# Interleaving the first two projection tiles per layer, with an earlier start for the weight loads and splits

A Trainium2 kernel in raw Bass, reviewed for correctness before it was run.

## The reference

~~~python
import jax, jax.numpy as jnp
from jax import lax
import numpy as np
D_MODEL = 1024
BATCH = 1
SEQ = 512
DEPTH = 2
HEAD_DIM = 64
N_HEADS_SB = 4
N_HEADS_FOX = 4
DIL_PATTERNS = ((128, 1), (512, 4), (2048, 16))
N_HEADS_PER_DIL = 4
N_HEADS_DIL = N_HEADS_PER_DIL * len(DIL_PATTERNS)
N_HEADS_MEM = 4
N_MEM = 256
N_BRANCH = 4
Q_BLOCK = 128
ROPE_THETA = 10000.0
EPS = 1e-6
NEG_BIG = -1e4
W_SB = N_HEADS_SB * HEAD_DIM
W_FOX = N_HEADS_FOX * HEAD_DIM
W_DILQKV = N_HEADS_DIL * HEAD_DIM
W_DIL = N_HEADS_PER_DIL * HEAD_DIM
W_MEM = N_HEADS_MEM * HEAD_DIM
IN_SPLITS = (W_SB,) * 4 + (W_FOX,) * 4 + (N_HEADS_FOX,) + (W_DILQKV,) * 3 + (W_DIL, W_MEM, W_MEM, N_BRANCH * D_MODEL)
D_IN = 4 * W_SB + 4 * W_FOX + N_HEADS_FOX + 3 * W_DILQKV + W_DIL + 2 * W_MEM + N_BRANCH * D_MODEL
kernel_name = 'hybrid_sb_fox_dilated_mem_gated'
F32 = jnp.float32
def rms_norm(x, g):
    x32 = x.astype(F32)
    y = x32 * lax.rsqrt(jnp.mean(x32 * x32, axis=-1, keepdims=True) + EPS)
    return (y * g.astype(F32)).astype(x.dtype)
def heads(t, n):
    return t.reshape(t.shape[:-1] + (n, HEAD_DIM))
def rope(x):
    S = x.shape[1]
    half = HEAD_DIM // 2
    inv = ROPE_THETA ** (-jnp.arange(half, dtype=F32) / half)
    ang = jnp.arange(S, dtype=F32)[:, None] * inv[None, :]
    cos = jnp.cos(ang)[None, :, None, :]
    sin = jnp.sin(ang)[None, :, None, :]
    x32 = x.astype(F32)
    x1, x2 = x32[..., :half], x32[..., half:]
    return jnp.concatenate([x1 * cos - x2 * sin, x2 * cos + x1 * sin], axis=-1).astype(x.dtype)
def stick_breaking_attention(q, k, v):
    B, S, H, _ = q.shape
    q = q * HEAD_DIM ** -0.5
    nb = S // Q_BLOCK
    outs = []
    for i in range(nb):
        n = i + 1
        qb = q[:, i * Q_BLOCK:(i + 1) * Q_BLOCK]
        kb, vb = k[:, :n * Q_BLOCK], v[:, :n * Q_BLOCK]
        z = jnp.einsum('bqhd,bkhd->bhqk', qb, kb, preferred_element_type=F32)
        qpos = i * Q_BLOCK + jnp.arange(Q_BLOCK)
        valid = jnp.arange(n * Q_BLOCK)[None, :] < qpos[:, None]
        z = jnp.where(valid, z, NEG_BIG).reshape(B, H, Q_BLOCK, n, Q_BLOCK)
        log_keep = jax.nn.log_sigmoid(-z)
        r_local = lax.cumsum(log_keep, axis=4, reverse=True)
        totals = r_local[..., 0]
        r_later = lax.cumsum(totals, axis=3, reverse=True) - totals
        a = jnp.exp(z + r_local + r_later[..., None]).reshape(B, H, Q_BLOCK, n * Q_BLOCK)
        outs.append(jnp.einsum('bhqk,bkhd->bqhd', a.astype(v.dtype), vb))
    return jnp.concatenate(outs, axis=1)
def forgetting_attention(q, k, v, log_f):
    B, S, H, _ = q.shape
    q = q * HEAD_DIM ** -0.5
    nb = S // Q_BLOCK
    Fk = jnp.transpose(lax.cumsum(log_f, axis=1), (0, 2, 1))[:, :, None, :]
    outs = []
    for i in range(nb):
        n = i + 1
        qb = q[:, i * Q_BLOCK:(i + 1) * Q_BLOCK]
        kb, vb = k[:, :n * Q_BLOCK], v[:, :n * Q_BLOCK]
        s = jnp.einsum('bqhd,bkhd->bhqk', qb, kb, preferred_element_type=F32) - Fk[..., :n * Q_BLOCK]
        qpos = i * Q_BLOCK + jnp.arange(Q_BLOCK)
        valid = jnp.arange(n * Q_BLOCK)[None, :] <= qpos[:, None]
        p = jax.nn.softmax(jnp.where(valid, s, -jnp.inf), axis=-1)
        outs.append(jnp.einsum('bhqk,bkhd->bqhd', p.astype(v.dtype), vb))
    return jnp.concatenate(outs, axis=1)
def dilated_window_attention(q, k, v, window, dilation):
    B, S, H, _ = q.shape
    scale = HEAD_DIM ** -0.5
    n_back = window // dilation
    L = S // dilation
    nb = -(-L // Q_BLOCK)
    Lp = nb * Q_BLOCK
    Bd = B * dilation
    def strided(t):
        t = t.reshape(B, L, dilation, H, HEAD_DIM).transpose(0, 2, 1, 3, 4)
        return t.reshape(Bd, L, H, HEAD_DIM)
    def band(t):
        t = jnp.pad(strided(t), ((0, 0), (Q_BLOCK, Lp - L), (0, 0), (0, 0)))
        t = t.reshape(Bd, nb + 1, Q_BLOCK, H, HEAD_DIM)
        return jnp.concatenate([t[:, :-1], t[:, 1:]], axis=2)
    qs = jnp.pad(strided(q), ((0, 0), (0, Lp - L), (0, 0), (0, 0))).reshape(Bd, nb, Q_BLOCK, H, HEAD_DIM)
    kb, vb = band(k), band(v)
    s = jnp.einsum('bnqhd,bnkhd->bnhqk', qs, kb, preferred_element_type=F32) * scale
    i = jnp.arange(Q_BLOCK)[:, None]
    c = jnp.arange(2 * Q_BLOCK)[None, :]
    dist = i + Q_BLOCK - c
    u_key = (jnp.arange(nb) * Q_BLOCK - Q_BLOCK)[:, None, None] + c[None]
    valid = (dist >= 0) & (dist <= n_back) & (u_key >= 0)
    s = jnp.where(valid[None, :, None], s, -jnp.inf)
    m = jnp.max(s, axis=-1, keepdims=True)
    p = jnp.exp(s - m)
    denom = jnp.sum(p, axis=-1, keepdims=True)
    o = jnp.einsum('bnhqk,bnkhd->bnqhd', (p / denom).astype(v.dtype), vb)
    lse = (m + jnp.log(denom))[..., 0]
    def unstrided(t):
        t = t[:, :L].reshape((B, dilation, L) + t.shape[2:])
        return jnp.swapaxes(t, 1, 2).reshape((B, S) + t.shape[3:])
    o = unstrided(o.reshape(Bd, Lp, H, HEAD_DIM))
    lse = unstrided(jnp.swapaxes(lse, 2, 3).reshape(Bd, Lp, H))
    return o, lse
def dilated_mixture(q, k, v):
    outs, lses = [], []
    for g, (window, dilation) in enumerate(DIL_PATTERNS):
        sl = slice(g * N_HEADS_PER_DIL, (g + 1) * N_HEADS_PER_DIL)
        o, lse = dilated_window_attention(q[:, :, sl], k[:, :, sl], v[:, :, sl], window, dilation)
        outs.append(o)
        lses.append(lse)
    w = jax.nn.softmax(jnp.stack(lses), axis=0)
    o = jnp.sum(w[..., None] * jnp.stack(outs).astype(F32), axis=0)
    return o.astype(q.dtype)
def memory_cross_attention(q, km, vm):
    s = jnp.einsum('bqhd,bmhd->bhqm', q, km, preferred_element_type=F32) * HEAD_DIM ** -0.5
    p = jax.nn.softmax(s, axis=-1)
    return jnp.einsum('bhqm,bmhd->bqhd', p.astype(vm.dtype), vm)
def hybrid_layer(x, mem, ln_g, mem_ln_g, qk_g, w_in, b_forget, w_mem_kv,
                 w_br_sb, w_br_fox, w_br_dil, w_br_mem, w_out):
    B, S, _ = x.shape
    h = rms_norm(x, ln_g)
    u = jnp.einsum('bsd,de->bse', h, w_in)
    split_idx = np.cumsum(IN_SPLITS)[:-1].tolist()
    (q_sb, k_sb, v_sb, z_sb, q_fx, k_fx, v_fx, z_fx, f_fx,
     q_dl, k_dl, v_dl, z_dl, q_mm, z_mm, gate_logits) = jnp.split(u, split_idx, axis=-1)
    o_sb = stick_breaking_attention(heads(q_sb, N_HEADS_SB), heads(k_sb, N_HEADS_SB),
                                    heads(v_sb, N_HEADS_SB)).reshape(B, S, W_SB)
    log_f = jax.nn.log_sigmoid((f_fx + b_forget).astype(F32))
    o_fx = forgetting_attention(rms_norm(heads(q_fx, N_HEADS_FOX), qk_g[0]),
                                rms_norm(heads(k_fx, N_HEADS_FOX), qk_g[1]),
                                heads(v_fx, N_HEADS_FOX), log_f).reshape(B, S, W_FOX)
    o_dl = dilated_mixture(rope(rms_norm(heads(q_dl, N_HEADS_DIL), qk_g[2])),
                           rope(rms_norm(heads(k_dl, N_HEADS_DIL), qk_g[3])),
                           heads(v_dl, N_HEADS_DIL)).reshape(B, S, W_DIL)
    mkv = jnp.einsum('bmd,de->bme', rms_norm(mem, mem_ln_g), w_mem_kv)
    km, vm = jnp.split(mkv, 2, axis=-1)
    o_mm = memory_cross_attention(rms_norm(heads(q_mm, N_HEADS_MEM), qk_g[4]),
                                  rms_norm(heads(km, N_HEADS_MEM), qk_g[5]),
                                  heads(vm, N_HEADS_MEM)).reshape(B, S, W_MEM)
    y_sb = jnp.einsum('bsc,cd->bsd', o_sb * jax.nn.silu(z_sb), w_br_sb)
    y_fx = jnp.einsum('bsc,cd->bsd', o_fx * jax.nn.silu(z_fx), w_br_fox)
    y_dl = jnp.einsum('bsc,cd->bsd', o_dl * jax.nn.silu(z_dl), w_br_dil)
    y_mm = jnp.einsum('bsc,cd->bsd', o_mm * jax.nn.silu(z_mm), w_br_mem)
    g = jax.nn.sigmoid(gate_logits.astype(F32)).astype(x.dtype).reshape(B, S, N_BRANCH, D_MODEL)
    merged = g[:, :, 0] * y_sb + g[:, :, 1] * y_fx + g[:, :, 2] * y_dl + g[:, :, 3] * y_mm
    return x + jnp.einsum('bsd,de->bse', merged, w_out)
def setup_inputs(seed: int = 0) -> dict:
    key = jax.random.key(seed)
    ks = jax.random.split(key, 13)
    def nrm(k, shape, fan_in):
        return jax.random.normal(k, shape, F32) * fan_in ** -0.5
    return {
        'x': jax.random.normal(ks[0], (BATCH, SEQ, D_MODEL), F32),
        'mem': jax.random.normal(ks[1], (BATCH, N_MEM, D_MODEL), F32),
        'ln_gain': 1.0 + 0.02 * jax.random.normal(ks[2], (DEPTH, D_MODEL), F32),
        'mem_ln_gain': 1.0 + 0.02 * jax.random.normal(ks[3], (DEPTH, D_MODEL), F32),
        'qk_gain': 1.0 + 0.02 * jax.random.normal(ks[4], (DEPTH, 6, HEAD_DIM), F32),
        'w_in': nrm(ks[5], (DEPTH, D_MODEL, D_IN), D_MODEL),
        'b_forget': jax.random.uniform(ks[6], (DEPTH, N_HEADS_FOX), F32, 2.0, 6.0),
        'w_mem_kv': nrm(ks[7], (DEPTH, D_MODEL, 2 * W_MEM), D_MODEL),
        'w_br_sb': nrm(ks[8], (DEPTH, W_SB, D_MODEL), W_SB),
        'w_br_fox': nrm(ks[9], (DEPTH, W_FOX, D_MODEL), W_FOX),
        'w_br_dil': nrm(ks[10], (DEPTH, W_DIL, D_MODEL), W_DIL),
        'w_br_mem': nrm(ks[11], (DEPTH, W_MEM, D_MODEL), W_MEM),
        'w_out': nrm(ks[12], (DEPTH, D_MODEL, D_MODEL), D_MODEL),
    }
def reference(x, mem, ln_gain, mem_ln_gain, qk_gain, w_in, b_forget, w_mem_kv,
              w_br_sb, w_br_fox, w_br_dil, w_br_mem, w_out):
    for l in range(DEPTH):
        x = hybrid_layer(x, mem, ln_gain[l], mem_ln_gain[l], qk_gain[l], w_in[l], b_forget[l],
                         w_mem_kv[l], w_br_sb[l], w_br_fox[l], w_br_dil[l], w_br_mem[l], w_out[l])
    return x
_drawn_inputs = setup_inputs
def setup_inputs(seed=0):
    import zlib
    import numpy as np
    out = dict(_drawn_inputs(seed))
    spreads = {}
    factors = {'ln_gain': 5.208, 'mem_ln_gain': 8.0, 'qk_gain': 8.0}
    for name, (base, spread) in spreads.items():
        noise = np.random.default_rng([zlib.crc32(name.encode()), seed]).standard_normal(out[name].shape)
        drawn = base * np.exp(spread * noise) if base else spread * noise
        out[name] = __import__('jax').numpy.asarray(drawn.astype(out[name].dtype))
    for name, factor in factors.items():
        out[name] = (out[name] * factor).astype(out[name].dtype)
    return out
~~~

## The kernel before

This version passed the check below.

Parts that the change does not touch are left out, as marked.

~~~python
from contextlib import ExitStack
import concourse.bass as bass
import numpy as np
from concourse import mybir
P = 128
D = 1024
S = 512
MEM = 256
DEPTH = 2
KT = D // P
HALF = KT // 2
TT = S // P
HD = 64
NH = 4
NG = 3
STRIDE = 4
ROPE_THETA = 10000.0
EPS = 1e-6
NEG = -1e30
EXP_CAP = 1e19
F_LOW = 32
BY_CLASS = 64
RAW_SLOTS = 4
SPLIT_SLOTS = 4
EARLY = SPLIT_SLOTS - 1
P_SLOTS = 3
ROOM_AT_END = 4
ROOM = 5
CONST_LOADS = 4 + 2 * DEPTH
F32 = mybir.dt.float32
F32R = mybir.dt.float32r
ALU = mybir.AluOpType
ACT = mybir.ActivationFunctionType
AX = mybir.AxisListType
DIL, SB, MM, FOX = "dil", "sb", "mem", "fox"
BRANCHES = (DIL, SB, MM, FOX)
W = NH * HD
COLS = {
# ... lines 39 to 44 left out
D_IN = GATE0 + 4 * D
GATE_ORDER = {SB: 0, FOX: 1, DIL: 2, MM: 3}
GAIN = {(FOX, "q"): 0, (FOX, "k"): 1, (DIL, "q"): 2, (DIL, "k"): 3, (MM, "q"): 4, (MM, "k"): 5}
OUT_BANK = (0, 1, 2, 0)
DIL_CHUNKS = 4
BLOCKS = {MM: (((0, 0, 2), (1, 2 * P, 2)), ((2, 0, 2), (3, 2 * P, 2))),
          FOX: (((3, 0, 4),), ((2, 0, 3), (0, 3 * P, 1)), ((1, 0, 2),))}
class Tile:
    def __init__(self, kind, branch, idx):
        self.kind, self.branch, self.idx = kind, branch, idx
        self.items = []
        self.n = 0
        self.width = MEM if kind in ("mk", "mv") else S
    @property
    def normed(self):
        return self.kind == "mk" or (self.kind in "qk" and self.branch != SB)
    @property
    def rope(self):
        return self.kind in "qk" and self.branch == DIL
    @property
    def raw(self):
        return self.kind not in ("g", "y", "o")
    @property
    def of_h(self):
        return self.kind not in ("mk", "mv", "y", "o")
def plan_layer():
    steps, tiles, stream = [], [], []
    def add(kind, *args):
        steps.append((kind, *args))
    def source(t):
        if t.kind in ("mk", "mv"):
            return [("kv", h, (t.idx + 2 * (t.kind == "mv")) * P) for h in range(2)]
        if t.kind == "g":
            return [("in", h, GATE0 + GATE_ORDER[t.branch] * D + t.idx * P) for h in range(2)]
        if t.kind == "y":
            return [(t.branch, 0, t.idx * P)]
        if t.kind == "o":
            return [("out", h, t.idx * P) for h in range(2)]
        return [("in", h, COLS[t.branch][t.kind] + t.idx * P) for h in range(2)]
    def source_tiles(item):
        return 2 if stream[item][0] in BRANCHES else HALF
    def new(kind, branch=None, idx=0):
        t = Tile(kind, branch, idx)
        t.n = len(tiles)
        for s in source(t):
            t.items.append(len(stream))
            stream.append(s)
        tiles.append(t)
        return t
    def row_scores(p):
        return [[("row", DIL, 2 * p + e, c + i) for i in range(2) for e in range(2)] for c in range(0, DIL_CHUNKS, 2)]
    def room():
        return [("room",)]
    def stick_breaking():
        order = [(p, j) for p in range(2) for j in reversed(range(TT))]
        def both(kind, s):
            return [(kind, *order[s], e) for e in range(2)]
        split = []
        for s in range(len(order) + 2):
            if s < len(order):
                yield both("sb_z", s) + both("sb_soft", s)
            if s == 0:
                yield room()
            if s >= 2:
                if s == len(order) + 1:
                    yield from [room()] * 2
                yield both("sb_pv", s - 2) + ([("pair", SB, order[s - 2][0])] if order[s - 2][1] == 0 else [])
                if order[s - 2][1] == 0:
                    split = [("og", SB, order[s - 2][0])]
            if 1 <= s <= len(order):
                yield from ([step] for step in both("sb_sum", s - 1))
            if s < len(order):
                yield both("sb_plus", s)
                yield split + room()
                split = []
                yield from [room()] * (TT - 1 - order[s][1])
        yield split
    def dilated():
        b = DIL
        order = [(p, c) for p in range(2) for c in range(DIL_CHUNKS)]
        later = []
        for s in range(len(order) + 1):
            unit = []
            if s < len(order):
                p, c = order[s]
                unit += [("col", b, 2 * p + e, c) for e in range(2)]
            for e in range(2):
                for _ in range(min(2, len(later)) if e else 0):
                    yield [later.pop(0)]
                if s >= 1:
                    p, c = order[s - 1]
                    h = 2 * p + e
                    unit.append(("pv", b, h, c))
                yield unit
                unit = []
                if s == 0 and e == 0:
                    yield from [room()] * 2
                if s == 0 or c < DIL_CHUNKS - 1:
                    continue
                yield [("fin", b, h)]
                later += [("inv", b, h), ("room",), ("fin2", b, h)]
                if e:
                    later += [("pair", b, p), ("og", b, p)]
        yield from ([step] for step in later)
    def by_rows():
        order = [(b, p, i) for b in (MM, FOX) for p in range(2) for i in range(len(BLOCKS[b]))]
        def both(kind, s):
            return [(kind, *order[s], e) for e in range(2)]
        split = []
        for s in range(len(order) + 1):
            yield (both("rs", s) if s < len(order) else []) + (both("rt", s - 1) if s else [])
            if s < len(order):
                yield both("rd", s)
            if s == 1:
                yield from [room()] * 2
            if s:
                b, p, i = order[s - 1]
                last = i == len(BLOCKS[b]) - 1
                yield both("rv", s - 1) + split + ([("pair", b, p)] if last else [])
                split = [("og", b, p)] if last else []
        yield split
    waiting = {2: [], 3: [], 4: [], 5: []}
    def dense(group, others=(), lag=1):
        others = list(others)
        weight = sum(map(len, others))
        places = sum(source_tiles(n) for t in group for n in t.items)
        done = given = 0
        order = [(t, h, i) for t in group for h, item in enumerate(t.items) for i in range(source_tiles(item))]
        for t, h, i in order:
            item = t.items[h]
            if i == 0:
                add("split", item + SPLIT_SLOTS - 1)
            add("mm", t, h, i)
            done += 1
            while given * places < weight * done:
                unit = others.pop(0)
                steps.extend(unit)
                given += len(unit)
            if i < source_tiles(item) - 1:
                continue
            if h == 0:
                if waiting[2] and waiting[2][-1].normed:
                    add("low", waiting[2][-1])
                for r in waiting[5]:
                    add("post5", r)
                waiting[5] = []
                while waiting[2] and len(waiting[2]) >= max(lag, 1 + waiting[2][0].normed) and not (waiting[3] and waiting[3][-1].rope and waiting[2][0].rope):
                    waiting[3].append(waiting[2].pop(0))
                    add("post2", waiting[3][-1])
            if h == len(t.items) - 1:
                add("post1", t)
                for r in waiting[3]:
                    add("post3", r)
                for r in waiting[4]:
                    add("post4", r)
                waiting[5] = waiting[4]
                waiting[4] = [r for r in waiting[3] if r.rope]
                waiting[3] = []
                waiting[2].append(t)
    def pair_of(kind, b):
        return [new(kind, b, i) for i in range(2)]
    def named(*names):
        return [new(kind, MM if kind[0] == "m" else DIL, i) for kind, i in names]
    dense(named(("q", 0), ("k", 0), ("q", 2), ("k", 2), ("q", 4), ("k", 4), ("q", 1), ("k", 1)),
          [room(), [("x_sum",)]] + [room()] * 4 + [[("mem_square",)]] + [room()] * 2 + [[("mem_rest",)]] + [room()] * 2 + [[("mem_sum",)]] + [room()], lag=2)
    dense(named(("v", 0), ("q", 3), ("k", 3), ("v", 2), ("q", 5), ("k", 5), ("v", 4)),
          [room()] * 2 + [unit for c in range(4) for unit in
                          ([("mem_high", c)] + ([("mem_low", c - 1)] if c else []), room())] + [[("mem_low", 3)], room()], lag=2)
    dense(named(("v", 1), ("mk", 0), ("v", 3), ("mk", 1), ("v", 5), ("z", 0), ("mv", 0), ("z", 1), ("mv", 1)),
          [room()] * 2 + row_scores(0) + [room()] * 6 + row_scores(1) + [room()] * 3 + [[("max", DIL)]] + [room()] * 4, lag=2)
    dense([new(kind, SB, i) for i in range(2) for kind in "qkv"] + [new("f", FOX)] + pair_of("z", SB)
          + pair_of("z", MM) + pair_of("q", MM) + pair_of("k", FOX),
          [*dilated(), *stick_breaking()] + [room()] * ROOM_AT_END)
    dense(pair_of("q", FOX) + pair_of("v", FOX) + pair_of("z", FOX) + [new("g", DIL, dt) for dt in range(KT)],
          [room(), *by_rows()], lag=2)
    for dt in range(KT):
        dense([new("g", SB, dt)] + ([new("y", FOX, dt - 1)] if dt else []))
        dense([new("g", MM, dt), new("y", DIL, dt), new("y", SB, dt)])
        dense([new("g", FOX, dt), new("y", MM, dt)])
    dense([new("y", FOX, KT - 1)])
    dense([new("o", None, dt) for dt in range(KT)])
    assert all(t.kind == "o" for t in waiting[2]) and not any(waiting[i] for i in (3, 4, 5))
    return steps, tiles, stream
class Signal:
    now = 0
    def __init__(self, sem, keys):
        self.sem = sem
        self.n = {k: i + 1 for i, k in enumerate(keys)}
        assert len(self.n) == len(keys)
    def of(self, key, ago=0):
        return self.sem, self.n[key] + (Signal.now - ago) * len(self.n)
    def before(self, key):
        n = self.of(key)[1] - 1
        return (self.sem, n) if n else None
class Ring:
    def __init__(self, n, users):
        self.n, self.users = n, users
        self.at = {u[0]: i for i, u in enumerate(users)}
    def slot(self, user):
        return (self.at[user] + Signal.now * len(self.users)) % self.n
    def before(self, user):
        i = self.at[user] - self.n
# ... lines 247 to 268 left out
IDENT, ONES, HEADSUM, LATER, EARLIER, M_CAUSAL, M_STRICT, M_BAND, M_COMB_T, M_COMB = range(10)
def build(nc, x_in, mem_in_dram, ln_gain, mem_ln_gain, qk_gain, w_in, b_forget, w_mem_kv, w_br, w_out,
          c_square, c_pick, c_rope, out):
    steps, tiles, stream = plan_layer()
    n_items = len(stream)
    all_items = DEPTH * n_items
    of_kind = lambda kind: [s[1:] for s in steps if s[0] == kind]
    x_dram = nc.dram_tensor("x_scratch", (P, KT * S), F32, kind="Internal").ap()
    ctx = ExitStack()
    with ctx:
        def sb(name, shape, dt=F32):
            return ctx.enter_context(nc.sbuf_tensor(name, shape, dt))
        def bank(name):
            return ctx.enter_context(nc.psum_tensor(name, [P, 512], F32))
        def sem(name):
            return ctx.enter_context(nc.semaphore(name))
        h_hi = sb("h_hi", [P, KT, S], F32R)
        h_lo = sb("h_lo", [P, KT, S], F32R)
        w_raw = sb("w_raw", [P, RAW_SLOTS, HALF * P])
        w_hi = sb("w_hi", [P, SPLIT_SLOTS, HALF * P], F32R)
        w_lo = sb("w_lo", [P, SPLIT_SLOTS, HALF * P], F32R)
        dq_hi, dq_lo, dk_hi, dk_lo = (sb(n, [P, 6, S], F32R) for n in ("dq_hi", "dq_lo", "dk_hi", "dk_lo"))
        sq_hi, sq_lo, sk_hi, sk_lo = (sb(n, [P, 2, S], F32R) for n in ("sq_hi", "sq_lo", "sk_hi", "sk_lo"))
# ... lines 292 to 354 left out
        T = bank("turn")
        R = [bank("score0"), bank("score1")]
# ... lines 357 to 370 left out
        x_back = sem("x_back")
        w_in_sem = [sem(f"w_in{i}") for i in range(RAW_SLOTS)]
        w_hi_ready, w_lo_ready, w_used = sem("w_hi_ready"), sem("w_lo_ready"), sem("w_used")
        def signal(name, keys):
# ... lines 375 to 379 left out
        def plain(t):
            return t.branch == SB and t.kind in ("q", "k")
        tile_at = {(t.kind, t.branch, t.idx): t.n for t in tiles}
        normed_tiles = [t.n for t in tiles if t.normed]
        rope_tiles = [t.n for t in tiles if t.normed and t.branch == DIL]
        v_tiles = [t.n for t in tiles if t.kind in ("v", "mv")]
        gates = posts(2, lambda t: t.kind in ("z", "g"))
        h_hi_ready = signal("h_hi_ready", range(KT))
# ... lines 388 to 424 left out
        y_gated = signal("y_gated", posts(1, lambda t: t.kind == "y"))
        y_added = signal("y_added", posts(1, lambda t: t.kind == "y" and t.branch != DIL and not last_y(t)))
        m_hi_ready = signal("m_hi_ready", range(KT))
        m_lo_ready = signal("m_lo_ready", range(KT - 1))
# ... lines 429 to 475 left out
        def raw_through(t):
# ... lines 477 to 482 left out
            return (normed_ready, t.n) if t.normed else (qk_lo_ready, t.n)
        dense_ring = Ring(2, [(t.n, *bank_taken(t)) for t in tiles])
        raw_ring = Ring(2, [(t.n, *raw_through(t)) for t in tiles if t.raw])
        sig_ring = Ring(2, [(t.n, z_ready, t.n) if t.kind == "z" else (t.n, y_gated, tile_at["y", t.branch, t.idx])
                            for t in tiles if t.kind == "z" or (t.kind == "g" and t.branch != DIL)])
        square_ring = Ring(2, [(t.n, normed_ready, t.n) if t.normed else (t.n, f_sum, "softplus")
                               for t in tiles if t.normed or t.kind == "f"])
        normed_users, turned_users = [[], []], [[], []]
        for s in steps:
# ... lines 492 to 499 left out
            elif s == ("max", DIL):
                normed_users[0].append(("max", max_ready, DIL))
            elif s[0] == "x_sum":
                turned_users[0].append(("x_sum", x_total, 0))
        normed_ring, turned_ring = [Ring(1, u) for u in normed_users], [Ring(1, u) for u in turned_users]
        gated_ring = Ring(2, [(n, y_added, n) for n in y_added.n] + [(tile_at["y", FOX, KT - 1], last_m, "sum")])
# ... lines 506 to 508 left out
        out_users = [[], [], []]
        in_other_bank = set([t.n for t in tiles if t.n in head_summed.n or t.n in v_turned.n
                             if t.branch == DIL or t.kind in ("mk", "mv")][1::2])
        for s in steps:
            if s[0] == "x_sum":
                turn_users.append(("x_sum", x_rstd, "ln"))
            elif s[0] == "post2" and s[1].normed:
                (out_users[2] if s[1].n in in_other_bank else turn_users).append((s[1].n, rstd_ln, s[1].n))
            elif s[0] == "post2" and s[1].n in v_turned.n:
                (out_users[2] if s[1].n in in_other_bank else turn_users).append((s[1].n, v_ready, s[1].n))
            elif s == ("max", DIL):
                turn_users.append((("max", DIL, 0), max_kept, DIL))
                out_users[2].append((("max", DIL, 1), max_ready, DIL))
            elif s[0] == "mem_sum":
                turn_users.append(("mem_sum", mem_rstd, "ln"))
            elif s[0] == "row":
                (out_users[s[2] % 2] if in_out_bank(s) else score_users).append((s, row_max, s[1:]))
# ... lines 526 to 549 left out
        turned_probs_ring = Ring(2, turned_probs_users)
        sb_n = {k: i for i, k in enumerate(sbk)}
        block = ctx.enter_context(nc.Block())
        def wait(eng, what):
# ... lines 554 to 561 left out
        def item_width(g):
            return (2 if stream[g % n_items][0] in BRANCHES else HALF) * P
        def global_item(n):
            return Signal.now * n_items + n
# ... lines 566 to 577 left out
        def square_parts(t):
            i = square_ring.slot(t.n)
            if t.rope or t.kind == "mk":
                return [part[:, i, 0:t.width] for part in (og_dil_hi, og_dil_lo)]
            if t.kind == "q" and t.branch == FOX:
# ... lines 583 to 588 left out
        def halves_there(t):
            i = rope_tiles.index(t.n)
            return halves_in[i % 2], 64 * (Signal.now * len(rope_tiles) // 2 + i // 2 + 1)
        def x_square_place(kt):
            return sig[:, kt % 2, :] if kt else turned[:, :]
# ... lines 594 to 601 left out
                return mk_hi[:, t.idx, :], mk_lo[:, t.idx, :]
            hi, lo = (q_of if t.kind == "q" else k_of)[t.branch]
            i = t.idx + (k_first[t.branch] if t.kind == "k" else 0)
            return hi[:, i, :], lo[:, i, :]
        def in_order(t, kept, src):
            if t.branch == DIL and t.idx >= 2:
                return kept.rearrange("p (r u) -> p r u", r=STRIDE), src.rearrange("p (u r) -> p r u", r=STRIDE)
            return kept, src
        @block.sync
        def _(sp):
            def load_item(g):
                layer, n = divmod(g, n_items)
                name, half, col = stream[n]
                if name in BRANCHES:
                    src = w_br[name][layer, :, :, col:col + P]
                    dst = w_raw[:, g % RAW_SLOTS, 0:2 * P].rearrange("p (k c) -> p k c", k=2)
                else:
                    full = {"in": w_in, "kv": w_mem_kv, "out": w_out}[name]
                    src = full[layer, :, half * HALF:(half + 1) * HALF, col:col + P]
                    dst = w_raw[:, g % RAW_SLOTS, :].rearrange("p (k c) -> p k c", k=HALF)
                sp.dma_start(dst, src).then_inc(w_in_sem[g % RAW_SLOTS], 16)
            load_item(0)
            for kt in range(KT):
                sp.dma_start(xT[:, kt, :], x_in[:, kt, :]).then_inc(x_loaded[kt], 16)
                if kt == 0:
                    for l in range(DEPTH):
                        sp.dma_start(ln_all[:, l * KT:(l + 1) * KT], ln_gain[l, :, :]).then_inc(params_in, 16)
                if kt == 2:
                    load_item(1)
            for n in range(2, RAW_SLOTS):
                load_item(n)
            for l in range(DEPTH):
                for a in range(2):
                    sp.dma_start(qk_g[a * HD:(a + 1) * HD, 6 * l:6 * l + 6], qk_gain[l, :, :]).then_inc(const_in, 16)
            sp.dma_start(rope[:, :, :], c_rope).then_inc(const_in, 16)
            stage = flat(probs[:, :, :])
            sp.dma_start(stage[:, 0:P], c_square[:, IDENT, :]).then_inc(const_in, 16)
            sp.dma_start(stage[:, P:9 * P].rearrange("p (a b) -> p a b", b=P), c_square[:, HEADSUM:, :])\
                .then_inc(const_in, 16)
            sp.dma_start(stage[0:NH, 9 * P:9 * P + NH], c_pick).then_inc(const_in, 16)
            for n in range(RAW_SLOTS, RAW_SLOTS + EARLY):
                sp.wait_ge(w_lo_ready, n - RAW_SLOTS + 1)
                load_item(n)
            saves = {RAW_SLOTS + 4 + 2 * kt: kt for kt in range(KT)}
            backs = {tiles[tile_at["y", DIL, kt]].items[-1] + 6: kt for kt in range(KT)}
            for l in range(DEPTH):
                Signal.now = l
                for s in steps:
                    if s[0] == "post3" and s[1].rope:
                        t = s[1]
                        i = rope_place(t)
                        sp.wait_ge(*normed_ready.of(t.n))
                        wait(sp, turned_ring[i].before(t.n))
                        for q in range(4):
                            sp.dma_start(turned_of[i][32 * q:32 * q + 32, :], normed_of[i][32 * (q ^ 1):32 * (q ^ 1) + 32, :])\
                                .then_inc(halves_in[i], 16)
                    if s[0] != "split":
                        continue
                    g = global_item(s[1])
                    if g + RAW_SLOTS < all_items:
                        sp.wait_ge(w_lo_ready, g + 1)
                        load_item(g + RAW_SLOTS)
                    n = s[1] + RAW_SLOTS
                    if s[1] == EARLY:
                        if l:
                            sp.wait_ge(*pair_gated.of(of_kind("pair")[-1], ago=1))
# ... lines 668 to 691 left out
        def _(pe):
# ... lines 693 to 708 left out
            for l in range(DEPTH):
                Signal.now = l
                def operand(t, kt):
                    if t.kind in ("mk", "mv"):
                        once(mem_lo_ready.of(kt // 2))
                        c = slice(kt % HALF * MEM, (kt % HALF + 1) * MEM)
                        return mem_hi[kt // HALF][:, c], mem_lo[kt // HALF][:, c]
                    if t.kind == "y":
                        once(og_lo_ready.of((t.branch, kt)))
# ... lines 718 to 728 left out
                for s in steps:
                    kind = s[0]
                    if kind == "x_sum":
                        once((setup, 2))
                        wait(pe, turn_ring.before("x_sum"))
                        if l:
                            pe.wait_ge(*x_summed.of(KT - 1, ago=1))
                        else:
                            pe.wait_ge(first_summed, KT - 1)
                        mm(T[:, :], ones, turned[:, :], start=True, stop=True).then_inc(x_total.sem, 1)
                    elif kind == "mem_sum":
                        wait(pe, turn_ring.before("mem_sum"))
                        pe.wait_ge(*mem_added.of(3))
                        for i in range(2):
                            last = mm(T[:, 0:MEM], ones, sig[:, 0, i * MEM:(i + 1) * MEM], start=i == 0, stop=i == 1)
                        last.then_inc(mem_total.sem, 1)
                    elif kind == "mm":
                        t, half, i = s[1:]
                        g = global_item(t.items[half])
                        o = dense_bank[dense_ring.slot(t.n)][:, 0:t.width]
                        parts = item_width(g) // P
                        if half == 0 and i == 0:
                            wait(pe, dense_ring.before(t.n))
                        if i == 0:
                            pe.wait_ge(w_lo_ready, g + 1)
                        xh, xl = operand(t, half * HALF + i)
                        wh = w_hi[:, g % SPLIT_SLOTS, i * P:(i + 1) * P]
                        wl = w_lo[:, g % SPLIT_SLOTS, i * P:(i + 1) * P]
                        start, stop = half == 0 and i == 0, half == len(t.items) - 1 and i == parts - 1
                        if t.kind == "f":
                            mm(o, wh, xh, start=start)
# ... lines 760 to 785 left out
                    elif kind == "row":
                        once((setup_pool, 3))
                        b, h, last_c = s[1:]
                        pair = h // 2
                        if h % 2 == 0 or last_c % 2 == 0:
                            continue
                        for c in (last_c - 1, last_c):
# ... lines 793 to 796 left out
                            if c < 2:
                                qk_there("q", b, pair)
                                qk_there("k", b, pair)
                                for n, (qt, at) in enumerate((((1, 0), (2, 2 * P)), ((3, 0), (0, 2 * P)))[c]):
                                    first = max(qt - 1, 0)
                                    width = (qt - first + 1) * P
                                    for h_, r_, bank_ in both:
                                        last = mm(bank_[:, at:at + width], dq_hi[r_, pair, qt * P:(qt + 1) * P],
                                                  dk_hi[r_, pair, first * P:(qt + 1) * P], start=n == 0, stop=n == 1)
                                        if n == 1:
                                            last.then_inc(row_done.sem, 1)
# ... lines 808 to 820 left out
                    elif kind == "max":
                        b = s[1]
                        pe.wait_ge(*row_max.of((b, NH - 1, DIL_CHUNKS - 1)))
                        for order in range(2):
                            wait(pe, (turn_ring, out_ring[2])[order].before(("max", b, order)))
                            for i in range(TT):
                                last = nc.tensor.transpose((T, A1)[order][0:NH, i * P:(i + 1) * P], negmax[:, order, i, :], ident)
                            last.then_inc(max_turned.sem, 1)
                    elif kind == "col":
# ... lines 830 to 889 left out
                    elif kind == "rs":
# ... lines 891 to 900 left out
                        key_tile = p + k_first[b]
                        for n, (qt, at, parts) in enumerate(BLOCKS[b][i]):
                            queries, keys = slice(qt * P, (qt + 1) * P), slice(0, parts * P)
                            for part in range(3):
# ... lines 905 to 926 left out
                    elif kind == "rv":
# ... lines 928 to 937 left out
                        blocks = [(qt, at + k * P, k) for qt, at, parts in BLOCKS[b][i] for k in range(parts)]
                        for n, (qt, at, k) in enumerate(blocks):
                            for e_, key in enumerate(keys):
                                last = mm(O[rows_of(e_), qt * P:(qt + 1) * P], v[:, k, p, e_, :],
                                          turned_probs[turned_probs_ring.slot(key)][:, at:at + P], start=i == n == 0)
                                if n == len(blocks) - 1:
                                    last.then_inc(rv_done.sem, 1)
                    elif kind == "sb_z":
# ... lines 946 to 954 left out
                        three_twice([(o_[:, 0:sb_width(j)], sk_hi[rows_of(e_), p, keys], sk_lo[rows_of(e_), p, keys],
                                      sq_hi[rows_of(e_), p, queries], sq_lo[rows_of(e_), p, queries])
                                     for e_, o_ in enumerate(banks)], True)
                        for o_ in banks:
                            mm(o_[:, 0:P], rc(IDENT), rc(M_STRICT), stop=True).then_inc(z_done.sem, 1)
# ... lines 960 to 974 left out
                            mm(a, rc(EARLIER), keep_hi[:, n, 0:sb_width(j)])
                            mm(a, rc(EARLIER), keep_lo[:, n, 0:sb_width(j)])
                        if e == 0:
                            continue
                        if j == TT - 1:
                            wait(pe, out_ring[0].before((SB, p)))
                        once(v_ready.of(tile_at["v", SB, p]))
                        for e_ in range(2):
                            mm(O[rows_of(e_), j * P:S], vt[:, j, p, e_, :],
                               probs[:, probs_ring.slot((p, j, e_)), 0:sb_width(j)], start=j == TT - 1, stop=j == 0)\
                                .then_inc(sb_pv_done.sem, 1)
        @block.scalar
        def _(act):
            def first_split(j):
                act.wait_ge(w_in_sem[j], 16)
                act.activation(w_hi[:, j, :], w_raw[:, j, :], ACT.Copy).then_inc(w_hi_ready, 1)
            def first_high(kt):
                act.wait_ge(x_loaded[kt], 16)
                act.activation(h_hi[:, kt, :], xT[:, kt, :], ACT.Copy, scale=ln_all[:, kt:kt + 1]).then_inc(first_h_hi, 1)
            def first_square(kt):
                if kt >= 3:
                    act.wait_ge(first_summed, kt - 2)
                act.activation(x_square_place(kt), xT[:, kt, :], ACT.Square).then_inc(first_squares, 1)
            act.preload_act_table_set("natural_log_exp_and_others")
            first_split(0)
            act.wait_ge(params_in, 16 * DEPTH)
            first_high(0)
            first_high(1)
            first_square(0)
            first_high(2)
            first_split(1)
            for kt in range(3, KT):
                first_square(kt - 2)
                first_high(kt)
            first_split(2)
            first_square(KT - 2)
            first_square(KT - 1)
            act.wait_ge(setup, 2)
            for l in range(DEPTH):
                Signal.now = l
                def log_exp(t):
                    act.wait_ge(*sig_capped.of(t.n))
                    act.activation(sig_place(t), sig_place(t), ACT.Ln).then_inc(sig_ln.sem, 1)
                    act.wait_ge(*sig_ln.of(t.n))
                    act.activation(sig_place(t), sig_place(t), ACT.Exp, scale=-1.0).then_inc(sig_ready.sem, 1)
                for s in steps:
                    kind = s[0]
                    if kind == "split":
                        g = global_item(s[1])
                        if g >= all_items:
                            continue
                        act.wait_ge(w_in_sem[g % RAW_SLOTS], 16 * (g // RAW_SLOTS + 1))
                        if g >= SPLIT_SLOTS:
                            act.wait_ge(w_used, g - SPLIT_SLOTS + 1)
                        c = slice(0, item_width(g))
                        act.activation(w_hi[:, g % SPLIT_SLOTS, c], w_raw[:, g % RAW_SLOTS, c], ACT.Copy)\
                            .then_inc(w_hi_ready, 1)
                    elif kind == "post1" and s[1].kind == "o":
                        if l == DEPTH - 1:
                            continue
                        kt = s[1].idx
                        act.wait_ge(*x_new.of(kt))
                        act.activation(h_hi[:, kt, :], xT[:, kt, :], ACT.Copy,
                                       scale=ln_all[:, (l + 1) * KT + kt:(l + 1) * KT + kt + 1]).then_inc(h_hi_ready.sem, 1)
                        if kt >= 3:
                            act.wait_ge(*x_summed.of(kt - 2))
                        act.activation(x_square_place(kt), xT[:, kt, :], ACT.Square).then_inc(x_squares.sem, 1)
                    elif kind in ("mem_square", "mem_rest"):
                        act.wait_ge(mem_in, 64 * (l + 1))
                        for c in range(3) if kind == "mem_square" else (3,):
                            if c == 3:
                                act.wait_ge(*mem_added.of(1))
                            act.activation(mem_square_place(c), memT[:, c, :], ACT.Square).then_inc(mem_squared.sem, 1)
                    elif kind == "mem_sum":
                        act.wait_ge(*mem_total.of(0))
                        act.activation(mem_rstd_row[:, :], T[:, 0:MEM], ACT.Ln, scale=1.0 / D, bias=eps).then_inc(mem_rstd.sem, 1)
                        act.wait_ge(*mem_rstd.of("ln"))
                        act.activation(mem_rstd_row[:, :], mem_rstd_row[:, :], ACT.Exp, scale=-0.5).then_inc(mem_rstd.sem, 1)
                    elif kind == "x_sum":
                        act.wait_ge(*x_total.of(0))
                        act.activation(x_rstd_row[:, :], T[:, :], ACT.Ln, scale=1.0 / D, bias=eps)\
# ... lines 1056 to 1187 left out
        def _(dve):
# ... lines 1189 to 1229 left out
            for l in range(DEPTH):
# ... lines 1231 to 1235 left out
                for s in steps:
# ... lines 1237 to 1246 left out
                    elif kind == "post1":
# ... lines 1248 to 1251 left out
                        elif t.kind == "g":
                            if t.branch != DIL:
                                wait(dve, sig_ring.before(t.n))
                            elif t.idx == 0:
                                dve.wait_ge(*plus_lo.of(sbk[-1]))
                                dve.wait_ge(*a_ready.of(sbk[-1]))
                        dve.wait_ge(w_used, global_item(t.items[-1]) + 1)
                        if t.of_h:
                            dve.wait_ge(*x_rstd.of("exp"))
# ... lines 1261 to 1278 left out
                        elif t.kind == "y" and t.branch == DIL:
# ... lines 1280 to 1282 left out
                            else:
                                dve.wait_ge(*og_lo_ready.of((FOX, 1)))
                                dve.wait_ge(*rv_done.of((FOX, 1, len(BLOCKS[FOX]) - 1, 1)))
                            dve.tensor_tensor(acc[t.idx % 2][:, :], bank_[:, :], sig_dil[:, t.idx, :], ALU.mult)\
                                .then_inc(y_gated.sem, 1)
# ... lines 1288 to 1471 left out
                    elif kind == "pair":
# ... lines 1473 to 1475 left out
                        if b != DIL:
                            wait(dve, og_lo_ready.before(key))
                            dve.wait_ge(*(sb_pv_done.of((p, 0, 1)) if b == SB else rv_done.of((b, p, len(BLOCKS[b]) - 1, 1))))
                            dve.tensor_tensor(o_norm[:, :], O[:, :], z, ALU.mult).then_inc(pair_gated.sem, 1)
                        else:
# ... lines 1481 to 1598 left out
def kernel(x, mem, ln_gain, mem_ln_gain, qk_gain, w_in, b_forget, w_mem_kv,
# ... lines 1600 to 1618 left out
    ap = {k[3:]: nc.dram_tensor(k, v.shape, mybir.dt.from_np(v.dtype), kind="ExternalInput").ap()
          for k, v in arrays.items()}
    result = nc.dram_tensor("result", (P, KT, S), F32, kind="ExternalOutput").ap()
# ... lines 1622 to 1631 left out
~~~

## The change

At the start of a layer the dilated q0 and k0 projections run together: each source tile of h feeds both before the next one is needed, so PE has twice the work while x is still arriving. `new_together` orders their weight halves q0/k0/q0/k0 in the stream, and `dense(..., together=first)` emits the matmuls in the same order. The first four weight blocks are loaded before and between the x tiles and all four are rounded on ACT in the preamble, so the loop skips item `EARLY` once. `x_sum` moves two places later to stay just ahead of the first `post1`.

~~~diff
--- before.py
+++ after.py
@@ -83,15 +83,19 @@
         return [("in", h, COLS[t.branch][t.kind] + t.idx * P) for h in range(2)]
     def source_tiles(item):
         return 2 if stream[item][0] in BRANCHES else HALF
     def new(kind, branch=None, idx=0):
-        t = Tile(kind, branch, idx)
-        t.n = len(tiles)
-        for s in source(t):
-            t.items.append(len(stream))
-            stream.append(s)
-        tiles.append(t)
-        return t
+        return new_together((kind, branch, idx))[0]
+    def new_together(*names):
+        group = [Tile(*name) for name in names]
+        for t in group:
+            t.n = len(tiles)
+            tiles.append(t)
+        for half in zip(*map(source, group)):
+            for t, s in zip(group, half):
+                t.items.append(len(stream))
+                stream.append(s)
+        return group
     def row_scores(p):
         return [[("row", DIL, 2 * p + e, c + i) for i in range(2) for e in range(2)] for c in range(0, DIL_CHUNKS, 2)]
     def room():
         return [("room",)]
@@ -163,14 +167,15 @@
                 yield both("rv", s - 1) + split + ([("pair", b, p)] if last else [])
                 split = [("og", b, p)] if last else []
         yield split
     waiting = {2: [], 3: [], 4: [], 5: []}
-    def dense(group, others=(), lag=1):
+    def dense(group, others=(), lag=1, together=()):
         others = list(others)
         weight = sum(map(len, others))
         places = sum(source_tiles(n) for t in group for n in t.items)
         done = given = 0
-        order = [(t, h, i) for t in group for h, item in enumerate(t.items) for i in range(source_tiles(item))]
+        order = [(t, h, i) for h in range(2) for i in range(HALF) for t in together]
+        order += [(t, h, i) for t in group if t not in together for h, item in enumerate(t.items) for i in range(source_tiles(item))]
         for t, h, i in order:
             item = t.items[h]
             if i == 0:
                 add("split", item + SPLIT_SLOTS - 1)
@@ -204,10 +209,11 @@
     def pair_of(kind, b):
         return [new(kind, b, i) for i in range(2)]
     def named(*names):
         return [new(kind, MM if kind[0] == "m" else DIL, i) for kind, i in names]
-    dense(named(("q", 0), ("k", 0), ("q", 2), ("k", 2), ("q", 4), ("k", 4), ("q", 1), ("k", 1)),
-          [room(), [("x_sum",)]] + [room()] * 4 + [[("mem_square",)]] + [room()] * 2 + [[("mem_rest",)]] + [room()] * 2 + [[("mem_sum",)]] + [room()], lag=2)
+    first = new_together(("q", DIL, 0), ("k", DIL, 0))
+    dense(first + named(("q", 2), ("k", 2), ("q", 4), ("k", 4), ("q", 1), ("k", 1)),
+          [room()] * 3 + [[("x_sum",)]] + [room()] * 2 + [[("mem_square",)]] + [room()] * 2 + [[("mem_rest",)]] + [room()] * 2 + [[("mem_sum",)]] + [room()], lag=2, together=first)
     dense(named(("v", 0), ("q", 3), ("k", 3), ("v", 2), ("q", 5), ("k", 5), ("v", 4)),
           [room()] * 2 + [unit for c in range(4) for unit in
                           ([("mem_high", c)] + ([("mem_low", c - 1)] if c else []), room())] + [[("mem_low", 3)], room()], lag=2)
     dense(named(("v", 1), ("mk", 0), ("v", 3), ("mk", 1), ("v", 5), ("z", 0), ("mv", 0), ("z", 1), ("mv", 1)),
@@ -625,12 +631,10 @@
                 sp.dma_start(xT[:, kt, :], x_in[:, kt, :]).then_inc(x_loaded[kt], 16)
                 if kt == 0:
                     for l in range(DEPTH):
                         sp.dma_start(ln_all[:, l * KT:(l + 1) * KT], ln_gain[l, :, :]).then_inc(params_in, 16)
-                if kt == 2:
-                    load_item(1)
-            for n in range(2, RAW_SLOTS):
-                load_item(n)
+                if kt % 2 == 0 and kt < 6:
+                    load_item(kt // 2 + 1)
             for l in range(DEPTH):
                 for a in range(2):
                     sp.dma_start(qk_g[a * HD:(a + 1) * HD, 6 * l:6 * l + 6], qk_gain[l, :, :]).then_inc(const_in, 16)
             sp.dma_start(rope[:, :, :], c_rope).then_inc(const_in, 16)
@@ -998,16 +1002,17 @@
             act.preload_act_table_set("natural_log_exp_and_others")
             first_split(0)
             act.wait_ge(params_in, 16 * DEPTH)
             first_high(0)
+            first_split(1)
             first_high(1)
             first_square(0)
             first_high(2)
-            first_split(1)
             for kt in range(3, KT):
                 first_square(kt - 2)
                 first_high(kt)
-            first_split(2)
+                if kt in (3, 4):
+                    first_split(kt - 1)
             first_square(KT - 2)
             first_square(KT - 1)
             act.wait_ge(setup, 2)
             for l in range(DEPTH):
@@ -1020,9 +1025,9 @@
                 for s in steps:
                     kind = s[0]
                     if kind == "split":
                         g = global_item(s[1])
-                        if g >= all_items:
+                        if g == EARLY or g >= all_items:
                             continue
                         act.wait_ge(w_in_sem[g % RAW_SLOTS], 16 * (g // RAW_SLOTS + 1))
                         if g >= SPLIT_SLOTS:
                             act.wait_ge(w_used, g - SPLIT_SLOTS + 1)
~~~

## The check

The check is the build for the chip, then a run in the instruction-level simulator with its race detector on. The run must end, and the outputs must be finite and agree with the reference within bounds. The ways it can end:

A. it passes
B. a data race: two accesses to the same memory (SBUF, PSUM or DRAM) that nothing orders, a PSUM bank conflict among them
C. a semaphore race: a wait that different increments can meet, or an increment or clear that is not ordered with a wait and can change what the wait sees
D. deadlock or hang: instructions wait on each other for ever, whether the build finds the cycle, the simulator stops, or the run times out
E. NaN or inf turns up in an output or on the way
F. wrong values: finite, but they differ from the reference by more than the check allows
G. a read of memory that was never written or still holds another tile's data, or an access out of bounds
H. the build refuses the kernel: no space, an operand or instruction that the hardware rules do not allow, or a check of the builder such as low-precision accumulation
I. the chip stops the program with an error

## The review, before the run

**Weight stream, safe.** Items 0..3 are q0h0, k0h0, q0h1, k0h1. Their `i == 0` places come in that order, so the steps are split 3, 4, 5, 6. Each item's last source tile also falls in item order, so if `w_used` rises there, it still rises in order. Split 4 needs `w_used >= 1`, and PE reaches that without split 4.

**ACT preamble, safe.** `first_split` runs for 0, 1, 2, 3, the last two at kt 3 and 4. `if g == EARLY or g >= all_items` skips only global item 3, because in layer 1 g is `n_items + 3`. `w_hi_ready` still rises once per item. SP issues items 1, 2, 3 at kt 0, 2, 4, and no wait precedes them.

**PSUM, safe.** q0 and k0 take slots 0 and 1 of `dense_ring`, which are separate banks, so the two open groups do not clear each other's written bits. In layer 1 the earlier wait for k0's bank is on the previous layer's last tile, whose `post1` is already earlier in the step order.

**x_sum, safe.** The weight is 14 over 64 places. `x_sum` is the fourth unit and is emitted at done = 14. q0's last matmul is place 15, so `x_sum` still precedes `post1` q0. The unit total is unchanged, so the mem steps keep their places.

**Post-processing plan, least trust.** `low` is added only at the end of a half 0, and only for the newest waiting tile: `if waiting[2] and waiting[2][-1].normed: add("low", waiting[2][-1])`. This relies on exactly one tile finishing between two such points.

- Old order: q0 finishes, then k0h0 ends and adds `low` q0; k0 finishes, then q2h0 ends and adds `low` k0.
- New order: q0h0 and k0h0 both end while `waiting[2]` is empty. Then q0h1 and k0h1 finish back to back, giving `waiting[2] = [q0, k0]`.
- At the end of q2h0, `[-1]` is k0. `low` k0 is added, then `post2` q0. No later step supplies `low` q0.

q0 is normed, and the test `1 + waiting[2][0].normed` before `post2` shows that `low` must come before the head sum. By its name and `square_parts`, it makes the low half of the squares. The final assertion in `plan_layer` does not count `low` steps, so the plan goes through. From q2 onward the plan is otherwise the old one.

**What follows, with numbers.** The `low` handler and its signal are not shown. If the signal is keyed by `normed_tiles`, it is one short per layer.

- `post2` q0 waits for 1 and is released by `low` k0. PE then uses a low half that q0's own step never finished. If nothing else wrote that part of `og_dil_lo`, it is unwritten memory, which the simulator holds as NaN.
- The next waits are each met by the following tile's `low`, so the shift stays hidden for a while.
- The first group has eight normed tiles but only seven `low` steps: k0, q2, k2, q4, k4, q1, k1.
- The next tile is v0, which is not normed. At the end of q3h0 no `low` is added, but `post2` k1 is, and it waits for 8.
- The eighth `low` is q3's. It needs q3's `post1`, which needs PE's q3h1 matmuls, and those stand after `post2` k1 in PE's own order. PE waits for ever.

If the signal is keyed from the `low` steps instead, looking up q0 fails during the build. If the simulator rejects the unwritten operand at q0's head sum, that comes before the stop.

**Numerics.** Nothing else changes a value. The interleave keeps the accumulation order within each tile.

Chances: A 0.06, B 0.04, C 0.02, D 0.37, E 0.17, F 0.03, G 0.17, H 0.13, I 0.01.

Forecast: D.

## The result

The version read memory that it had not written, or went out of bounds.

~~~text
RuntimeError: Attempt to read data for sbuf tensor og_dil_lo (id: 22) accessed memory that's uninitialized
~~~

## The repair

A later version passed the same check. Against the failing version:

~~~diff
--- before.py
+++ after.py
@@ -182,20 +182,21 @@
             add("mm", t, h, i)
             done += 1
             while given * places < weight * done:
                 unit = others.pop(0)
                 steps.extend(unit)
                 given += len(unit)
             if i < source_tiles(item) - 1:
                 continue
             if h == 0:
-                if waiting[2] and waiting[2][-1].normed:
-                    add("low", waiting[2][-1])
+                for r in waiting[2]:
+                    if r.normed and ("low", r) not in steps[-200:]:
+                        add("low", r)
                 for r in waiting[5]:
                     add("post5", r)
                 waiting[5] = []
                 while waiting[2] and len(waiting[2]) >= max(lag, 1 + waiting[2][0].normed) and not (waiting[3] and waiting[3][-1].rope and waiting[2][0].rope):
                     waiting[3].append(waiting[2].pop(0))
                     add("post2", waiting[3][-1])
             if h == len(t.items) - 1:
                 add("post1", t)
                 for r in waiting[3]:
~~~

## Why

**The fault.** The change makes two tiles finish back to back, but `dense` still gives a `low` step to only one waiting tile at each point. The lines are these, in `dense`:

`if waiting[2] and waiting[2][-1].normed:`
`add("low", waiting[2][-1])`

They run only at the end of a tile's half 0, and they look only at the newest entry.

**Order of events in the plan.**
- Before the change, q0 finished alone. At the end of k0's half 0, `waiting[2]` was [q0], and q0 got its `low`.
- After the change, `order = [(t, h, i) for h in range(2) for i in range(HALF) for t in together]` ends both halves 0 while `waiting[2]` is empty. No `low` is added.
- Both halves 1 then end one after the other, each adding `post1`. `waiting[2]` becomes [q0, k0].
- At the end of q2's half 0 the newest entry is k0. `low` k0 is added. The length 2 meets `max(lag, 1 + waiting[2][0].normed)` = 2, so `post2` q0 follows.
- q0 leaves `waiting[2]` there, so it never gets a `low`. The final assertion of `plan_layer` does not look at `low` steps.

**From the plan to the message.** `square_parts` places the squares of a tile with `rope` in `og_dil_hi` and `og_dil_lo` at `i = square_ring.slot(t.n)`. `new_together` gives q0 the number 0 and k0 the number 1. They are the first two users of a ring of 2, so in layer 0 q0 has plane 0 and k0 plane 1. If `low` writes the low part, as its name suggests, the `low` of k0 fills plane 1 and leaves plane 0 of `og_dil_lo` unwritten. The named tensor in "sbuf tensor og_dil_lo (id: 22) accessed memory that's uninitialized" fits q0's low part. The step that reads it is taken to be q0's head sum in `post2`.

**The repair.** Its one hunk replaces the look at the last entry with `for r in waiting[2]:`. At the end of q2's half 0 it now adds `low` q0 and then `low` k0, both ahead of `post2` q0.

The test `("low", r) not in steps[-200:]` is needed as well. k0 is still waiting at the end of k2's half 0, and without the test it would get a second `low` there. A window of 200 steps is a blunt way to remember this. It holds because a waiting tile stays only for about one further dense tile.

The low half is now really produced before it is read, so this cures the fault and does not merely silence the check. The hunk contains nothing unrelated. The interleaving, the load order and the preamble splits stay as in the failing version, and the later version passes with them.

**What is not settled.** The message names neither the reading instruction nor the plane. The handlers of `low` and `post2`, and the keys of their signal, are among the lines left out. That the build went through rules out a failed key lookup for q0. It is consistent with q0's wait for a first increment being met by k0's `low`, but no run shows that count. Whether the kernel would also have stopped later for want of one increment was not run.

## On a chip

Yes, it would very likely do harm: q0's sum of squares would take in whatever bytes stood in that plane instead of the low half, so its norm would be wrong with no error at that point. This rests on the printed code and on what `low` is taken to do, since its handler is left out. No skill page used here says what SBUF holds before a first write, and a later hang over the missing increment depends on lines left out.

## The review in hindsight

The review found the cause and chose another letter. It named the lines and traced `waiting[2] = [q0, k0]`. It concluded "No later step supplies `low` q0", which is the fault as the repair shows it.

The step that went wrong is the choice between consequences. The forecast rests on a stop at `post2` k1, which comes seven dense tiles later in step order than q0's head sum. The review itself wrote "If the simulator rejects the unwritten operand at q0's head sum, that comes before the stop", yet gave that outcome 0.17 against 0.37.

It left "If nothing else wrote that part of `og_dil_lo`" open. `square_parts` with `square_ring.slot` gives q0 plane 0 and k0 plane 1, so k0's `low` cannot have filled q0's plane. The visible use of those tiles for gated outputs comes in a later group. Only a write in the lines left out could have saved the read. That computation would have put the unwritten read first.

## What to carry to other kernels

When work is reordered so that two producers finish together, check every planner rule that looks only at the newest or last entry of a queue: it may have relied on exactly one arrival between two visits. Count each kind of planned step per tile, and let an assertion check that each tile got the ones it needs. When a missing step has several consequences, put them in execution order and work out which buffer plane each one touches: in the simulator, a read of unwritten memory can end the run long before a count falls short.
